# A change to a kernel

A Trainium2 kernel in raw Bass. Each change is traced through the code before it is run; then its result is given, and at the end why.

## The inputs

From the reference program:

~~~python
D_MODEL = 1024
BATCH = 1
SEQ = 2048
DEPTH = 1
HEAD_DIM = 64
FOX_HEADS = 8
FOX_WIDTH = FOX_HEADS * HEAD_DIM
DIFF_HEADS = 4
DIFF_V_DIM = 2 * HEAD_DIM
DIFF_WIDTH = DIFF_HEADS * DIFF_V_DIM
DIFF_QK_WIDTH = DIFF_HEADS * 2 * HEAD_DIM
MIX_WIDTH = FOX_WIDTH + DIFF_WIDTH
D_FF = 4 * D_MODEL
Q_BLOCK = 128
RMS_EPS = 1e-6
FORGET_BIAS_INIT = 3.0
LAMBDA_INIT_STD = 0.1
IN_SPLITS = (FOX_WIDTH, FOX_WIDTH, FOX_WIDTH, FOX_HEADS, DIFF_QK_WIDTH, DIFF_QK_WIDTH, DIFF_WIDTH)
IN_COLS = sum(IN_SPLITS)
kernel_name = "hybrid_fox_diffattn_block"
_drawn_inputs = setup_inputs
def setup_inputs(seed: int = 0) -> dict:
    key = jax.random.key(seed)
    ks = jax.random.split(key, 16)
    f32 = jnp.float32
    def gain(k, n):
        return 1.0 + 0.02 * jax.random.normal(k, (DEPTH, n), f32)
    return {
        "x": jax.random.normal(ks[0], (BATCH, SEQ, D_MODEL), f32),
        "g_pre_mix": gain(ks[1], D_MODEL),
        "w_in": jax.random.normal(ks[2], (DEPTH, D_MODEL, IN_COLS), f32) * D_MODEL ** -0.5,
        "b_forget": FORGET_BIAS_INIT + 0.1 * jax.random.normal(ks[3], (DEPTH, FOX_HEADS), f32),
        "lambda_q1": LAMBDA_INIT_STD * jax.random.normal(ks[4], (DEPTH, HEAD_DIM), f32),
        "lambda_k1": LAMBDA_INIT_STD * jax.random.normal(ks[5], (DEPTH, HEAD_DIM), f32),
        "lambda_q2": LAMBDA_INIT_STD * jax.random.normal(ks[6], (DEPTH, HEAD_DIM), f32),
        "lambda_k2": LAMBDA_INIT_STD * jax.random.normal(ks[7], (DEPTH, HEAD_DIM), f32),
        "g_subln": gain(ks[8], DIFF_V_DIM),
        "w_out": jax.random.normal(ks[9], (DEPTH, MIX_WIDTH, D_MODEL), f32) * MIX_WIDTH ** -0.5,
        "g_post_mix": gain(ks[10], D_MODEL),
        "g_pre_mlp": gain(ks[11], D_MODEL),
        "w_up": jax.random.normal(ks[12], (DEPTH, D_MODEL, D_FF), f32) * D_MODEL ** -0.5,
        "w_down": jax.random.normal(ks[13], (DEPTH, D_FF, D_MODEL), f32) * D_FF ** -0.5,
        "g_post_mlp": gain(ks[14], D_MODEL),
    }
def setup_inputs(seed=0):
    import zlib
    import numpy as np
    out = dict(_drawn_inputs(seed))
    spreads = {}
    factors = {'b_forget': 23.312,
     'g_subln': 3.849,
     'g_post_mix': 10.567,
     'g_pre_mlp': 37.481,
     'g_post_mlp': 60.904}
    for name, (base, spread) in spreads.items():
        noise = np.random.default_rng([zlib.crc32(name.encode()), seed]).standard_normal(out[name].shape)
        drawn = base * np.exp(spread * noise) if base else spread * noise
        out[name] = __import__('jax').numpy.asarray(drawn.astype(out[name].dtype))
    for name, factor in factors.items():
        out[name] = (out[name] * factor).astype(out[name].dtype)
    return out
~~~

## The kernel

This version passes the check below. Parts that the changes do not touch are left out, as marked.

~~~python
from collections import defaultdict, namedtuple
from contextlib import ExitStack
import concourse.bass as bass
from concourse import mybir
F32 = mybir.dt.float32
F32R = mybir.dt.float32r
ALU = mybir.AluOpType
ACT = mybir.ActivationFunctionType
AX = mybir.AxisListType
P = 128
D = 1024
S = 2048
KT = D // P
RT = S // P
HD = 64
DFF = 4 * D
EPS = 1e-6
FOX_HEADS = 8
DIFF_HEADS = 4
LAM_INIT = 0.2
LOGIT_COL = 3 * FOX_HEADS * HD
FOX, DIFF = 0, 1
ROOT = D ** -0.5
MASKED = -float(2 ** 100)
def f32(ap):
    return ap.bitcast(F32)
class Room:
    def __init__(self, nc, ctx, stage):
        self.nc, self.ctx, self.stage = nc, ctx, stage
    def sb(self, name, shape, dt=F32):
        return self.ctx.enter_context(self.nc.sbuf_tensor(f"{self.stage}_{name}", shape, dt))
    def ps(self, name, shape):
        return self.ctx.enter_context(self.nc.psum_tensor(f"{self.stage}_{name}", shape, F32))
    def sem(self, name):
        return self.ctx.enter_context(self.nc.semaphore(f"{self.stage}_{name}"))
Job = namedtuple("Job", "what n rb bank out")
def projection_jobs():
    names = []
    for g in range(4):
        names += [("logit", 0, g), ("qk", 0, g), ("qk", 1, g)]
    for c in range(2, 16):
        for rb in range(4):
            names.append(("qk", c, rb))
            if (c, rb) == (4, 0):
                names.append(("carry", 0, 0))
        if c % 8 == 7:
            names += [("val", c // 8, t) for t in range(RT)]
    jobs, outs = [], 0
    for m, (what, n, rb) in enumerate(names):
        bank = m % 4 if m < 12 else m % 8
        jobs.append(Job(what, n, rb, bank, outs if what != "carry" else None))
        outs += what != "carry"
    return jobs
def weight_pieces():
    jobs = projection_jobs()
    last = {}
    for m, job in enumerate(jobs):
        last[job.what, job.n] = m
    pieces = [("qk", 0, -1), ("qk", 1, -1)]
    for half in range(2):
# ... lines 61 to 72 left out
def column_of(what, n):
    if what == "qk":
        return n * P if n < 8 else LOGIT_COL + FOX_HEADS + (n - 8) * P
# ... lines 76 to 82 stand in the diff
    XR = 3
    OR = 4
    logits = nc.dram_tensor("logits", [2, H, S], F32).ap()
    jobs = projection_jobs()
# ... lines 87 to 89 left out
    for m, job in enumerate(jobs):
        last_job[job.what, job.n] = m
    before = {}
    on_bank = {}
    for m, job in enumerate(jobs):
        before[m] = on_bank.get(job.bank)
        on_bank[job.bank] = m
    splits_after = defaultdict(list)
    for z, (_, _, m) in enumerate(pieces):
# ... lines 99 to 104 stand in the diff
        for n, part in enumerate(parts):
            sequence.append(part)
# ... lines 107 to 109 left out
    with ExitStack() as ctx:
        r = Room(nc, ctx, "pj")
        ident = r.sb("ident", [P, P])
        ss = r.sb("ss", [P, RT])
        ms = r.sb("ms", [P, RT])
# ... lines 115 to 126 stand in the diff
            xin = e_room.sb("xin", [P, XR, D])
            xn = e_room.sb("xn", [P, 2, D])
# ... lines 129 to 131 left out
            wl = e_room.sb("wl", [P, KT, 2 * H], F32R)
# ... lines 133 to 140 left out
        v_hi = r.sb("v_hi", [P, KT, 512], F32R)
        v_lo = r.sb("v_lo", [P, KT, 512], F32R)
# ... lines 143 to 151 left out
        h_hi_ready = r.sem("h_hi_ready")
        h_ready = r.sem("h_ready")
        wl_ready = r.sem("wl_ready")
        w_hi_ready = r.sem("w_hi_ready")
        w_ready = r.sem("w_ready")
# ... lines 157 to 165 stand in the diff
        gate_act = r.sem("gate_act")
        block = ctx.enter_context(nc.Block())
# ... lines 168 to 173 stand in the diff
            slot = out_sb[:, job.out % OR, :]
            if job.what == "qk":
                return slot[:, z * 512:(z + 1) * 512]
            width = 64 if job.n == FOX else P
            return slot.rearrange("p (g z c) -> p g z c", z=2, c=width)[:, :, z, :]
        def acc_view(job):
            bank = acc[:, job.bank, :]
# ... lines 181 to 185 left out
        def split_to(z):
# ... lines 187 to 189 left out
            cols = slice(n * P, (n + 1) * P)
            return v_hi[:, :, cols], v_lo[:, :, cols]
        @block.sync
        def _(sp):
# ... lines 194 to 216 left out
            for job in jobs:
                if job.what == "logit":
# ... lines 219 to 229 stand in the diff
                pool.wait_ge(ss_ready, t + 1)
                pool.tensor_tensor(ms[:, t:t + 1], ss[:, t:t + 1], eps[:, :], ALU.add).then_inc(rstd_step, 1)
                pool.wait_ge(rstd_step, 2 * t + 1)
                pool.tensor_tensor(rstd[:, t:t + 1], ms[:, t:t + 1], power[:, :], ALU.pow).then_inc(rstd_step, 1)
            def split_lo(z):
                hi, lo = split_to(z)
                pool.wait_ge(w_hi_ready, z + 1)
                pool.tensor_tensor(lo, raw[:, z % 2], f32(hi), ALU.subtract).then_inc(w_ready, 1)
# ... lines 238 to 243 left out
            pool.affine_select(out=ident[:, :], in_=ident[:, :], compare_op=ALU.not_equal, fill=1.0,
                               base=0, pattern=[[-1, P]], channel_multiplier=1).then_inc(const_ready, 1)
# ... lines 246 to 254 left out
            split_lo(0)
            scale_row(4)
# ... lines 257 to 262 stand in the diff
            pool.memset(negs[:, :], -1.0).then_inc(rows_ready, 1)
            pool.memset(zeros[:, :], 0.0).then_inc(rows_ready, 1)
# ... lines 265 to 268 left out
            pool.affine_select(out=tri[:, :], in_=ones[:, :], compare_op=ALU.is_gt, fill=0.0,
                               base=0, pattern=[[1, P]], channel_multiplier=-1).then_inc(rows_ready, 1)
            pool.wait_ge(rows_ready, 5 + D4)
            pool.affine_select(out=tri[:, :].rearrange("p (h s) -> p h s", s=SEGS),
                               in_=tri[:, :].rearrange("p (h s) -> p h s", s=SEGS), compare_op=ALU.is_ge,
                               fill=0.0, base=0, pattern=[[-SEGS, H], [0, SEGS]], channel_multiplier=1)\
# ... lines 275 to 278 left out
            for rows, k, src in ((q_rows, 1, zeros), (q_rows, 2, ones), (q_rows, 3, zeros),
                                 (k_rows, 0, negs), (k_rows, 1, zeros), (k_rows, 3, zeros)):
                pool.dma_start(segments(rows, H, H + D4, k), src[0:D4 * SEGS, :]).then_inc(rows_stored, 16)
            for rows, k, src in ((q_rows, 2, negs), (q_rows, 3, negs), (k_rows, 0, ones), (k_rows, 1, ones)):
                pool.dma_start(segments(rows, 0, H, k), src[:, :]).then_inc(rows_stored, 16)
            for piece in range(2, len(pieces)):
                if pieces[piece][0] == "val0" and pieces[piece][1] == 0:
                    for k, src, step in ((0, c_hi, GATES - 1), (1, c_lo, GATES)):
                        pool.wait_ge(gate_step, step)
# ... lines 288 to 293 stand in the diff
            def square(t):
                act.wait_ge(x_loaded[t % XR], 16 * (t // XR + 1))
# ... lines 296 to 310 left out
            def store(job):
                act.wait_ge(evacuated, jobs.index(job) + 1)
                src = f32(out_sb[:, job.out % OR, :])
# ... lines 314 to 316 left out
                elif job.what == "qk":
                    act.dma_start(qk[job.n, :, :, job.rb * 512:(job.rb + 1) * 512].rearrange("z p n -> p z n"),
                                  src.rearrange("p (z n) -> p z n", z=2)).then_inc(stored[job.out % OR], 16)
                else:
                    act.dma_start(vals[job.n, :, job.rb * P:(job.rb + 1) * P, :].rearrange("i p c -> p i c"),
                                  src.rearrange("p (i c) -> p i c", c=256)).then_inc(stored[job.out % OR], 16)
# ... lines 323 to 325 left out
            act.activation(wl[:, :, 0:H], wl_raw[:, :, :], ACT.Copy).then_inc(wl_ready, 1)
            waiting = None
# ... lines 328 to 334 stand in the diff
                        split_hi(m - 2)
                    continue
# ... lines 337 to 339 left out
                if job.out is not None:
                    if job.what != "logit":
                        act.wait_ge(multiplied, m + 1)
                        if job.out >= OR:
                            act.wait_ge(stored[job.out % OR], 16 * (job.out // OR))
                        act.activation(out_view(job, 0), acc_view(job), ACT.Copy, scale=scale_of(job))\
                            .then_inc(out_hi, 1)
                    if waiting is not None:
                        store(waiting)
                    waiting = job
# ... lines 350 to 355 stand in the diff
                for z in splits_after[m]:
                    split_hi(z)
            store(waiting)
        @block.vector
        def _(dve):
            def normalise(t):
# ... lines 362 to 364 left out
                dve.scalar_tensor_tensor(out=xn[:, t % 2, :], in0=xin[:, t % XR, :], scalar=rstd[:, t:t + 1],
                                         in1=gain[:, :], op0=ALU.mult, op1=ALU.mult).then_inc(xn_ready, 1)
# ... lines 367 to 372 left out
            for t in range(2):
                normalise(t)
# ... lines 375 to 382 stand in the diff
                if hi < KT:
                    continue
                job = jobs[m]
                if job.what == "logit":
                    dve.wait_ge(multiplied, m + 1)
                    if job.out >= OR:
                        dve.wait_ge(stored[job.out % OR], 16 * (job.out // OR))
# ... lines 390 to 419 left out
                if m == carry_job - 4:
                    dve.wait_ge(gate_act, 2)
                    link(dve.tensor_tensor(t1[:, :], t1[:, :], lw[:, :], ALU.subtract))
                    link(dve.scalar_tensor_tensor(out=t1[:, :], in0=z[:, :], scalar=0.0, in1=t1[:, :],
# ... lines 424 to 429 stand in the diff
            for what, m, lo, hi in sequence:
                if what == "flip":
                    pe.wait_ge(xn_ready, m + 1)
                    if m > 1:
                        pe.wait_ge(h_ready, m - 1)
# ... lines 435 to 439 left out
                if lo == 0:
                    if before[m] is not None:
                        pe.wait_ge(evacuated, before[m] + 1)
# ... lines 443 to 475 stand in the diff
PROB_COLUMNS = 141 * 128
PRING = 4
TRING = 3
# ... lines 479 to 485 left out
def attention_blocks():
    blocks, qb = [], 0
    for u in range(8):
        kind, i = u % 2, u // 2
        order = (0, 1, 2, 3) if kind == FOX else (1, 3, 2, 0)
        for J in order:
            for s in range(2 if kind == FOX else 1):
                blocks.append(Block(len(blocks), kind, i, J, s, u, qb))
            qb += 1
    return blocks
def attention_scores(blocks):
    scores = []
# ... lines 498 to 515 left out
    places, former, owner, at = {}, {}, [None] * (PROB_COLUMNS // P), 0
# ... lines 517 to 527 left out
    def __init__(self):
        self.steps, self.number, self.lines = [], {}, {}
    def step(self, what, arg, engine, holds, urgency, after=(), result=None, line=None):
# ... lines 531 to 533 left out
        after = [self.number[a] for a in after if a is not None]
# ... lines 535 to 540 left out
        for n, (_, _, _, _, _, _, after, ahead) in enumerate(self.steps):
# ... lines 542 to 580 left out
def attention_steps(blocks, scores, turns):
# ... lines 582 to 586 left out
    for sc in scores:
# ... lines 588 to 599 left out
    def load(what, arg, urgency, after=()):
        holds = 0.6 if what == "load_v" else 2.6
        if (what, arg) not in loaded:
# ... lines 603 to 605 left out
        held = u - (2 if p < 2 else 1)
        user, last = ("score", last_score) if what == "load_k" else ("pv", last_pv)
        load(what, (u, p), urgency, [(user, last[held, p])] if held >= 0 else ())
    def variance(b, urgency):
        before = diffs.index(b) - 1
# ... lines 611 to 617 left out
        pair = pairs[q]
# ... lines 619 to 635 left out
    for b in blocks:
        ahead, mine, fox = by_block[b.n], turns_of[b.n], b.kind == FOX
        load("load_q", q_blocks[b.qb], b.n - 2, [("score", last_q[b.qb - 2])] if b.qb >= 2 else ())
        for k, sc in enumerate(ahead):
# ... lines 640 to 704 left out
        elif b.s == 1:
            due.append(["spread", b.qb, SPREAD_LAG])
        if b is blocks[-1]:
# ... lines 708 to 714 stand in the diff
    steps = attention_steps(blocks, scores, turns)
    places, former = probability_columns(blocks)
    pairs = [[b for b in blocks if b.qb == q] for q in range(blocks[-1].qb + 1)]
# ... lines 718 to 721 left out
    for what, arg in steps:
        if what in ("turn", "var", "spread"):
# ... lines 724 to 732 left out
    for sc in scores:
# ... lines 734 to 741 left out
    def k_slot(u, p):
        return 2 * (u % 2) + p if p < 2 else 2 + p
    def k_value(u, p, fox, diff):
        return sum(fox if w % 2 == FOX else diff for w in range(u + 1) if k_slot(w, p) == k_slot(u, p))
    def q_value(b):
        return sum(64 if w.kind == FOX else 80 for w in {v.qb: v for v in blocks}.values()
# ... lines 748 to 771 stand in the diff
        corr = r.sb("corr", [P, SETS, 4, 2])
        total = r.sb("total", [P, SETS, 4, 2])
        factor = r.sb("factor", [P, SETS, 4, 2])
        row = r.sb("row", [P, 2, 4])
# ... lines 776 to 796 stand in the diff
        corrected = r.sem("corrected")
# ... lines 798 to 812 left out
        o_pow = r.sem("o_pow")
# ... lines 814 to 818 left out
        def tile1(sc):
            return probs1[:, tile_no[sc.b, sc.a] % 2, sc.lo:sc.lo + sc.width]
        def wait_mixed(eng, b, a):
# ... lines 822 to 868 stand in the diff
                    if held >= 0:
                        sp.wait_ge(p_used, max(t.n for t in turns if blocks[t.b].u == held and t.j // 4 == p) + 1)
                    sp.dma_start(f32(v_sb[:, k_slot(u, p)]),
                                 vals[u % 2, u // 2, 512 * p:512 * p + 512, :].rearrange("(t k) c -> k t c", k=P))\
                      .then_inc(v_loaded[k_slot(u, p)], 16)
                elif what == "store":
                    q, first = arg, pairs[arg][0]
                    sp.wait_ge(x_free, ring_at["spread", q] + 1)
                    sp.dma_start(mixT[first.i + (0 if first.kind == FOX else 4), :, 512 * first.J:512 * first.J + 512],
                                 o_sb[:, q % ORING, :]).then_inc(o_stored[q % ORING], 16)
            for s in range(ORING):
# ... lines 880 to 896 stand in the diff
                ins.then_inc(row_step, 1)
                pool.wait_ge(row_step, steps_done[0])
            for what, arg in steps:
                if what == "fix":
                    n, a = arg
                    low = probs[:, places[n, a]:places[n, a] + 1024]
                    first, second = (sc for sc in scores if (sc.b, sc.a) == arg and side(sc) == 0)
# ... lines 904 to 907 left out
                elif what == "mix" and arg[1] not in DVE_TILES:
# ... lines 909 to 911 left out
                    base = mix_done[arg]
# ... lines 913 to 932 left out
                elif what == "rows":
                    b, par = arg, arg.n % SETS
                    if b.kind == FOX:
# ... lines 936 to 938 left out
                        if b.qb >= 2:
                            pool.wait_ge(x_ready, ring_at["spread", b.qb - 2] + 1)
                        if last_score[b.n].parts == 2:
                            pool.wait_ge(corrected, top_no[last_score[b.n].g] + 1)
                            row_link(pool.tensor_tensor(total[:, par, :, 0], rsum[:, par, :, 0, 0],
                                                        corr[:, par, :, 0], ALU.mult))
                            row_link(pool.tensor_tensor(total[:, par, :, 0], total[:, par, :, 0],
                                                        rsum[:, par, :, 0, 1], ALU.add))
# ... lines 947 to 953 stand in the diff
                        d = diff_no[b.n]
                        sums = total[:, par, :, 0] if last_score[b.n].parts == 2 else rsum[:, par, :, 0, 0]
                        pool.wait_ge(chained, chain_done[b.n, 0])
                        if d >= 4:
                            pool.wait_ge(x_free, ring_at["var", diffs[d - 4]] + 1)
                        pool.tensor_tensor(squares[:, d % 4, :], sums, sums, ALU.mult).then_inc(squared, 1)
                elif what == "o_pow":
                    q = arg.qb
# ... lines 962 to 977 stand in the diff
                    act.wait_ge(topped, top_no[sc.g] + 1)
                    act.activation(corr[:, par, sc.a, s:s + 1], nmax[:, par, sc.a, s, 0:1], ACT.Exp, scale=-1.0,
# ... lines 980 to 1007 left out
                elif what == "o_half":
# ... lines 1009 to 1012 left out
                    act.activation(o_half[:, :], ps_o[64:P, :], ACT.Copy).then_inc(o_half_ready, 1)
                elif what == "o_sq":
                    d = diff_no[arg.n]
                    act.wait_ge(p_used, last_turn[arg.n].n + 1)
                    if d:
                        act.wait_ge(x_ready, ring_at["var", diffs[d - 1]] + 1)
# ... lines 1019 to 1039 stand in the diff
                ins.then_inc(chained, 1)
                if needed:
                    dve.wait_ge(chained, links[0])
            for what, arg in steps:
                if what == "max":
                    sc, par, s = arg, arg.b % SETS, side(arg)
                    dve.wait_ge(scored, sc.g + 1)
# ... lines 1047 to 1109 left out
                elif what == "o_var":
# ... lines 1111 to 1113 left out
                    if d:
                        dve.wait_ge(o_pow, d)
                    dve.scalar_tensor_tensor(out=var[:, :], in0=squares[:, d % 4, :], scalar=EPS,
# ... lines 1117 to 1123 stand in the diff
                seen.add(key)
                return new
            for what, arg in steps:
                if what == "score":
# ... lines 1128 to 1135 left out
                    for lo in range(sc.lo, sc.lo + sc.width, 512):
                        p = lo // 512
                        if first_use(("k", b.u, p)):
                            pe.wait_ge(k_loaded[k_slot(b.u, p)], k_value(b.u, p, 64, 80))
                        width = min(512, sc.lo + sc.width - lo)
                        chunks.append((k_slot(b.u, p), width, lo - sc.lo))
                    for slot, width, at in chunks:
# ... lines 1143 to 1149 stand in the diff
                                         k1[:, slot, sc.s, 0:width], start=False, stop=True)
                    last.then_inc(scored, 1)
# ... lines 1152 to 1188 left out
                elif what == "var":
                    at = ring_at["var", arg]
# ... lines 1191 to 1197 stand in the diff
                    q, at, first = arg, ring_at["spread", arg], pairs[arg][0]
                    if first.kind == FOX:
                        pe.wait_ge(summed, fox_no[pairs[q][1].n] + 1)
                    else:
                        pe.wait_ge(o_pow, diff_no[first.n] + 1)
                    pe.wait_ge(x_free, at - TRING + 1)
# ... lines 1204 to 1210 left out
def mix_out(nc, mixT, w_out, x, g_post_mix, g_pre_mlp, x2, h2T, rows_hi, rows_lo):
    with ExitStack() as ctx:
        r = Room(nc, ctx, "mo")
        w_hi = r.sb("w_hi", [P, KT, D], F32R)
        w_lo = r.sb("w_lo", [P, KT, D], F32R)
# ... lines 1216 to 1221 left out
        h_hi = r.sb("h_hi", [P, 2, KT, P], F32R)
        h_lo = r.sb("h_lo", [P, 2, KT, P], F32R)
        g_post = r.sb("g_post", [P, D])
        g_pre = r.sb("g_pre", [P, D])
        ident = r.sb("ident", [P, P])
# ... lines 1227 to 1230 left out
        acc = r.ps("acc", [P, 2, D])
# ... lines 1232 to 1241 left out
        multiplied = r.sem("multiplied")
# ... lines 1243 to 1247 left out
        h_hi_ready = r.sem("h_hi_ready")
        h_ready = r.sem("h_ready")
# ... lines 1250 to 1428 left out
def mlp(nc, h_hi, h_lo, h2T, w_up, w_down, x2, g_post_mlp, out):
# ... lines 1430 to 1434 left out
    RB = SW // 512
    UB = FT * RB
    YB = ST * D // 512
    XS = 4
# ... lines 1439 to 1479 left out
        stored = [r.sem(f"stored{s}") for s in range(XS)]
# ... lines 1481 to 1758 left out
def hybrid_block(nc, x, g_pre_mix, w_in, b_forget, lambda_q1, lambda_k1, lambda_q2, lambda_k2,
                 g_subln, w_out, g_post_mix, g_pre_mlp, w_up, w_down, g_post_mlp, out):
    qk = nc.dram_tensor("qk", [16, 2, P, S], F32).ap()
    vals = nc.dram_tensor("vals", [2, 4, S, 256], F32).ap()
    q_rows = nc.dram_tensor("q_rows", [4, FOX_HEADS + DIFF_HEADS, S], F32).ap()
    k_rows = nc.dram_tensor("k_rows", [4, FOX_HEADS + DIFF_HEADS, S], F32).ap()
# ... lines 1765 to 1772 stand in the diff
        rows_lo = r.sb("rows_lo", [P, KT, S // 2], F32R)
        mix_out(nc, mixT, w_out, x, g_post_mix, g_pre_mlp, x2, h2T, rows_hi, rows_lo)
# ... lines 1775 to 1792 left out
~~~

## The check

Each version is built for the chip and then run in the instruction-level simulator with its race detector on. The run must end, and the outputs must be finite and agree with the reference within bounds. A version can fail by a data race, a semaphore race, a deadlock, NaN or inf, wrong values, a read of memory that it has not written, or a refusal by the build. The simulator fills memory that was never written with NaN and refuses most reads of bytes that still belong to an earlier tile. The race detector takes semaphore waits and drains, with what follows from them, as order. Queue order serves between TensorE's matmuls and transposes, except in the row-tile case below; on another engine it does not order a compute instruction's write after an earlier compute instruction's read, whatever the distance. It also counts as data races, when nothing orders them, two engines on one PSUM bank and 32-partition quadrant, reads included; two matmuls from different row tiles of one tiling mode into one bank and quadrant; and two Pool instructions in which different Q7 cores both read or both write the same 16 partitions, the cores being counted from each operand's start partition. A wait on an engine's compute instruction covers its earlier compute instructions. Most reads of SBUF or PSUM bytes last written under another tensor's name are refused, padding included.

## Change 1, to the kernel above

~~~diff
--- before.py
+++ after.py
@@ -76,7 +76,54 @@
     if what == "val0":
         return 1024 + n * P
     return LOGIT_COL + FOX_HEADS + 1024 + n * P
-def project(nc, x, g_pre_mix, w_in, b_forget, qk, vals, q_rows, k_rows):
+class Lasting:
+    def __init__(self, nc, ctx):
+        with ExitStack() as first:
+            r = Room(nc, first, "pj")
+            self.out_sb = r.sb("out_sb", [P, 4, 1024], F32R)
+            self.h_early = r.sb("h_early", [P, 2, KT, S // 2], F32R)
+        r = Room(nc, ctx, "at")
+        self.p_hi = r.sb("p_hi", [P, 4, 512], F32R)
+        self.p_lo = r.sb("p_lo", [P, 4, 512], F32R)
+        self.q1 = r.sb("q1", [P, 2, 2, 512], F32R)
+        self.q2 = r.sb("q2", [P, 2, 2, 512], F32R)
+        self.k1 = r.sb("k1", [P, 6, 2, 512], F32R)
+        self.k2 = r.sb("k2", [P, 6, 2, 512], F32R)
+        self.ident_r = r.sb("ident_r", [P, P], F32R)
+        self.mask_q = r.sb("mask_q", [P, P], F32R)
+        self.mean = r.sb("mean", [P, 1])
+        self.half_power = r.sb("half_power", [P, 4])
+        self.inverse = r.sb("inverse", [P, 4])
+        self.lam_s = r.sb("lam_s", [P, 4])
+        self.nlam = r.sb("nlam", [P, 1])
+        self.gsub = r.sb("gsub", [P, 1])
+        self.stored = [r.sem(f"stored{s}") for s in range(4)]
+        self.rows_stored = r.sem("rows_stored")
+        self.q_loaded = [r.sem(f"q_loaded{n}") for n in range(2)]
+        self.k_loaded = [r.sem(f"k_loaded{n}") for n in range(6)]
+def load_query(sp, b, keep, qk, q_rows):
+    n, cols = b.qb % 2, slice(512 * b.J, 512 * b.J + 512)
+    src = qk[(0 if b.kind == FOX else 8) + b.i, :, :, cols].rearrange("z (s r) n -> z r s n", s=2)
+    sp.dma_start(f32(keep.q1[0:64, n]), src[0]).then_inc(keep.q_loaded[n], 16)
+    sp.dma_start(f32(keep.q1[64:P, n]), src[1]).then_inc(keep.q_loaded[n], 16)
+    sp.dma_start(f32(keep.q2[64:P, n]), src[0]).then_inc(keep.q_loaded[n], 16)
+    if b.kind == FOX:
+        sp.dma_start(f32(keep.q2[0:4, n]), q_rows[:, 2 * b.i:2 * b.i + 2, cols]).then_inc(keep.q_loaded[n], 16)
+    else:
+        for s in range(2):
+            sp.dma_start(f32(keep.q2[0:4, n, s]), q_rows[:, FOX_HEADS + b.i, cols]).then_inc(keep.q_loaded[n], 16)
+def load_keys(sp, u, p, n, keep, qk, k_rows):
+    kind, i, cols = u % 2, u // 2, slice(512 * p, 512 * p + 512)
+    src = qk[(4 if kind == FOX else 12) + i, :, :, cols].rearrange("z (s r) n -> z r s n", s=2)
+    sp.dma_start(f32(keep.k1[0:64, n]), src[0]).then_inc(keep.k_loaded[n], 16)
+    sp.dma_start(f32(keep.k1[64:P, n]), src[0]).then_inc(keep.k_loaded[n], 16)
+    sp.dma_start(f32(keep.k2[64:P, n]), src[1]).then_inc(keep.k_loaded[n], 16)
+    if kind == FOX:
+        sp.dma_start(f32(keep.k2[0:4, n]), k_rows[:, 2 * i:2 * i + 2, cols]).then_inc(keep.k_loaded[n], 16)
+    else:
+        for s in range(2):
+            sp.dma_start(f32(keep.k2[0:4, n, s]), k_rows[:, FOX_HEADS + i, cols]).then_inc(keep.k_loaded[n], 16)
+def project(nc, keep, x, g_pre_mix, w_in, b_forget, lams, g_subln, qk, vals, q_rows, k_rows):
     H, D4 = FOX_HEADS, DIFF_HEADS
     SEGS = P // H
     SEG = S // SEGS
@@ -99,6 +146,10 @@
         splits_after[m].append(z)
     hi_no = {m: sum(1 for job in jobs[:m + 1] if job.what in ("qk", "val")) for m in range(len(jobs))}
     carry_job = next(m for m, job in enumerate(jobs) if job.what == "carry")
+    early_done = next(m for m, job in enumerate(jobs) if job.what == "val" and job.n == DIFF and job.rb == RT // 2 - 1)
+    blocks = attention_blocks()
+    early_queries = [next(b for b in blocks if b.qb == q) for q in range(2)]
+    out_sb, stored, rows_stored = keep.out_sb, keep.stored, keep.rows_stored
     sequence = [("flip", t, 0, 0) for t in range(4)]
     for g in range(4):
         parts = [("job", 3 * g, 0, KT)] + [("job", 3 * g + n, lo, lo + 4) for n in (1, 2) for lo in (0, 4)]
@@ -115,12 +166,11 @@
         rstd = r.sb("rstd", [P, RT])
         power = r.sb("power", [P, 1])
         eps = r.sb("eps", [P, 1])
-        h_hi = r.sb("h_hi", [P, KT, S], F32R)
-        h_lo = r.sb("h_lo", [P, KT, S], F32R)
+        h_late = r.sb("h_late", [P, 2, KT, S // 2], F32R)
         raw = r.sb("raw", [P, 2, KT, P])
         w_hi = r.sb("w_hi", [P, 2, KT, P], F32R)
         w_lo = r.sb("w_lo", [P, 2, KT, P], F32R)
-        out_sb = r.sb("out_sb", [P, OR, 1024], F32R)
+        lam_in = r.sb("lam_in", [P, 4, HD])
         acc = r.ps("acc", [P, 8, 512])
         with ExitStack() as early:
             e_room = Room(nc, early, "pje")
@@ -157,9 +207,12 @@
         multiplied = r.sem("multiplied")
         out_hi = r.sem("out_hi")
         evacuated = r.sem("evacuated")
-        stored = [r.sem(f"stored{s}") for s in range(OR)]
         rows_ready = r.sem("rows_ready")
-        rows_stored = r.sem("rows_stored")
+        const_loaded = r.sem("const_loaded")
+        const_pool = r.sem("const_pool")
+        const_dve = r.sem("const_dve")
+        const_act = r.sem("const_act")
+        cleared = r.sem("cleared")
         b_loaded = r.sem("b_loaded")
         z_loaded = r.sem("z_loaded")
         gate_step = r.sem("gate_step")
@@ -168,6 +221,10 @@
         w_v = w_in.rearrange("o (t p) c -> p (o t) c", p=P)
         ROWS = 16 * 16
         GATES = 13
+        def held(z, row, rows):
+            half = keep.h_early if row < S // 2 else h_late
+            at = row % (S // 2)
+            return half[:, z, :, at:at + rows]
         def pair(t):
             return acc[:, 4 + 2 * (t % 2):6 + 2 * (t % 2), :].rearrange("p b (k r) -> p (b k) r", r=P)
         def out_view(job, z):
@@ -219,11 +276,22 @@
                     sp.wait_ge(stored[job.out % OR], 16 * (job.out // OR + 1))
             for n, dst in enumerate((z, z2)):
                 sp.dma_start(dst[:, :], logits[n].rearrange("h (s j) -> (h s) j", j=SEG)).then_inc(z_loaded, 16)
+            for n, v in enumerate(lams):
+                sp.dma_start(lam_in[:, n, :], v[0:1, :].to_broadcast([P, HD])).then_inc(const_loaded, 16)
+            sp.dma_start(keep.gsub[:, :], g_subln.rearrange("o d -> d o")).then_inc(const_loaded, 16)
             for piece in range(4, len(pieces)):
                 load_piece(piece)
-            for s in range(OR):
-                sp.wait_ge(stored[s], 16 * sum(1 for job in jobs if job.out is not None and job.out % OR == s))
+            for job in jobs:
+                if job.what == "qk" and job.n in (0, 4):
+                    sp.wait_ge(stored[job.out % OR], 16 * (job.out // OR + 1))
             sp.wait_ge(rows_stored, ROWS)
+            sp.wait_ge(multiplied, early_done + 1)
+            sp.wait_ge(cleared, 1)
+            load_query(sp, early_queries[0], keep, qk, q_rows)
+            sp.wait_ge(cleared, 2)
+            load_keys(sp, 0, 0, 0, keep, qk, k_rows)
+            load_query(sp, early_queries[1], keep, qk, q_rows)
+            load_keys(sp, 0, 1, 1, keep, qk, k_rows)
         @block.gpsimd
         def _(pool):
             def scale_row(t):
@@ -257,6 +325,15 @@
             split_lo(1)
             for t in range(5, RT):
                 scale_row(t)
+            for t in (keep.ident_r, keep.mask_q):
+                pool.memset(f32(t[:, :]), 0.0).then_inc(const_pool, 1)
+            pool.memset(keep.mean[:, :], 1.0 / P).then_inc(const_pool, 1)
+            pool.memset(keep.half_power[:, :], -0.5).then_inc(const_pool, 1)
+            pool.memset(keep.inverse[:, :], -1.0).then_inc(const_pool, 1)
+            pool.wait_ge(const_pool, 2)
+            for t, op, fill in ((keep.ident_r, ALU.not_equal, 1.0), (keep.mask_q, ALU.is_ge, MASKED)):
+                pool.affine_select(out=t[:, :], in_=f32(t[:, :]), compare_op=op, fill=fill,
+                                   base=0, pattern=[[-1, P]], channel_multiplier=1).then_inc(const_pool, 1)
             pool.iota(pos[:, :], pattern=[[1, SEG]], base=0, channel_multiplier=SEG,
                       allow_small_or_imprecise_dtypes=True).then_inc(rows_ready, 1)
             pool.memset(ones[:, :], 1.0).then_inc(rows_ready, 1)
@@ -288,6 +365,9 @@
                         pool.dma_start(segments(q_rows, 0, H, k), f32(src[:, :])).then_inc(rows_stored, 16)
                         pool.dma_start(segments(k_rows, 0, H, k + 2), f32(src[:, :])).then_inc(rows_stored, 16)
                 split_lo(piece)
+            pool.wait_ge(multiplied, early_done + 1)
+            pool.memset(f32(keep.q2[0:64, :, :, :]), 0.0).then_inc(cleared, 1)
+            pool.memset(f32(keep.k2[0:64, :, :, :]), 0.0).then_inc(cleared, 1)
         @block.scalar
         def _(act):
             act.preload_act_table_set("natural_log_exp_and_others")
@@ -328,7 +408,7 @@
             for what, m, lo, hi in sequence:
                 if what == "flip":
                     act.wait_ge(flipped, m + 1)
-                    act.activation(h_hi[:, :, bass.ts(m, P)], pair(m), ACT.Copy).then_inc(h_hi_ready, 1)
+                    act.activation(held(0, m * P, P), pair(m), ACT.Copy).then_inc(h_hi_ready, 1)
                     if m + 3 < RT:
                         square(m + 3)
                     if m in (2, 3):
@@ -350,6 +430,9 @@
                 if m == carry_job - 7:
                     act.wait_ge(gate_step, 3)
                     act.activation(e[:, :], az[:, :], ACT.Exp, scale=-1.0).then_inc(gate_act, 1)
+                if m == carry_job + 4:
+                    act.wait_ge(const_dve, 2)
+                    act.activation(keep.lam_s[:, 2:4], keep.lam_s[:, 0:2], ACT.Exp).then_inc(const_act, 1)
                 if m == carry_job - 5:
                     act.wait_ge(gate_step, 4)
                     act.activation(lw[:, :], w[:, :], ACT.Ln).then_inc(gate_act, 1)
@@ -375,8 +458,8 @@
             for what, m, lo, hi in sequence:
                 if what == "flip":
                     dve.wait_ge(h_hi_ready, m + 1)
-                    dve.tensor_tensor(h_lo[:, :, bass.ts(m, P)], pair(m), f32(h_hi[:, :, bass.ts(m, P)]),
-                                      ALU.subtract).then_inc(h_ready, 1)
+                    dve.tensor_tensor(held(1, m * P, P), pair(m), f32(held(0, m * P, P)), ALU.subtract)\
+                       .then_inc(h_ready, 1)
                     if m + 2 < RT:
                         normalise(m + 2)
                     continue
@@ -424,6 +507,23 @@
                                                   op0=ALU.min, op1=ALU.add))
                     dve.wait_ge(rows_ready, 6 + D4)
                     link(dve.tensor_tensor_scan(c[:, :], t1[:, :], zeros[:, :], 0.0, ALU.add, ALU.add))
+                if m == carry_job + 2:
+                    dve.wait_ge(const_pool, 7)
+                    dve.wait_ge(const_loaded, 80)
+                    lam_v = lam_in[:, :, :].rearrange("p (a b) d -> p a b d", b=2)
+                    dve.tensor_tensor(lam_v[:, :, 0, :], lam_v[:, :, 0, :], lam_v[:, :, 1, :], ALU.mult)\
+                       .then_inc(const_dve, 1)
+                    dve.wait_ge(const_dve, 1)
+                    dve.tensor_reduce(keep.lam_s[:, 0:2], lam_v[:, :, 0, :], AX.X, ALU.add).then_inc(const_dve, 1)
+                if m == carry_job + 6:
+                    dve.wait_ge(const_act, 1)
+                    dve.tensor_tensor(keep.nlam[:, :], keep.lam_s[:, 3:4], keep.lam_s[:, 2:3], ALU.subtract)\
+                       .then_inc(const_dve, 1)
+                    dve.wait_ge(const_dve, 3)
+                    dve.tensor_scalar(keep.nlam[:, :], keep.nlam[:, :], LAM_INIT, None, ALU.subtract)\
+                       .then_inc(const_dve, 1)
+                    dve.tensor_scalar(keep.gsub[:, :], keep.gsub[:, :], 1.0 - LAM_INIT, None, ALU.mult)\
+                       .then_inc(const_dve, 1)
         @block.tensor
         def _(pe):
             pe.wait_ge(const_ready, 4)
@@ -443,33 +543,32 @@
                     elif m >= 12:
                         pe.wait_ge(h_ready, RT)
                 if job.what == "logit":
-                    rows = slice(job.rb * 512, (job.rb + 1) * 512)
+                    h_hi, h_lo = (held(z, job.rb * 512, 512) for z in range(2))
                     pe.wait_ge(wl_ready, 2)
                     pe.wait_ge(h_ready, 4 * job.rb + 4)
                     for k in range(KT):
-                        pe.matmul(acc[0:2 * H, job.bank, :], wl[:, k, :], h_hi[:, k, rows], start=(k == 0),
-                                  stop=False)
-                        last = pe.matmul(acc[0:2 * H, job.bank, :], wl[:, k, :], h_lo[:, k, rows],
+                        pe.matmul(acc[0:2 * H, job.bank, :], wl[:, k, :], h_hi[:, k], start=(k == 0), stop=False)
+                        last = pe.matmul(acc[0:2 * H, job.bank, :], wl[:, k, :], h_lo[:, k],
                                          start=False, stop=(k == KT - 1))
                 elif job.what == "carry":
                     pe.wait_ge(gate_step, GATES - 3)
                     last = pe.matmul(acc[:, job.bank, 0:1], tri[:, :], c[:, SEG - 1:SEG], start=True, stop=True)
                 elif job.what == "qk":
-                    rows = slice(job.rb * 512, (job.rb + 1) * 512)
+                    h_hi, h_lo = (held(z, job.rb * 512, 512) for z in range(2))
                     s = job.n % 2
                     pe.wait_ge(w_ready, piece_at["qk", job.n] + 1)
                     for k in range(lo, hi):
-                        pe.matmul(acc[:, job.bank, :], w_hi[:, s, k], h_hi[:, k, rows], start=(k == 0), stop=False)
-                        pe.matmul(acc[:, job.bank, :], w_hi[:, s, k], h_lo[:, k, rows], start=False, stop=False)
-                        last = pe.matmul(acc[:, job.bank, :], w_lo[:, s, k], h_hi[:, k, rows],
+                        pe.matmul(acc[:, job.bank, :], w_hi[:, s, k], h_hi[:, k], start=(k == 0), stop=False)
+                        pe.matmul(acc[:, job.bank, :], w_hi[:, s, k], h_lo[:, k], start=False, stop=False)
+                        last = pe.matmul(acc[:, job.bank, :], w_lo[:, s, k], h_hi[:, k],
                                          start=False, stop=(k == KT - 1))
                 else:
-                    rows = bass.ts(job.rb, P)
+                    h_hi, h_lo = (held(z, job.rb * P, P) for z in range(2))
                     pe.wait_ge(w_ready, piece_at[f"val{job.n}", 3] + 1)
                     for k in range(KT):
-                        pe.matmul(acc[:, job.bank, :], h_hi[:, k, rows], v_hi[:, k, :], start=(k == 0), stop=False)
-                        pe.matmul(acc[:, job.bank, :], h_lo[:, k, rows], v_hi[:, k, :], start=False, stop=False)
-                        last = pe.matmul(acc[:, job.bank, :], h_hi[:, k, rows], v_lo[:, k, :],
+                        pe.matmul(acc[:, job.bank, :], h_hi[:, k], v_hi[:, k, :], start=(k == 0), stop=False)
+                        pe.matmul(acc[:, job.bank, :], h_lo[:, k], v_hi[:, k, :], start=False, stop=False)
+                        last = pe.matmul(acc[:, job.bank, :], h_hi[:, k], v_lo[:, k, :],
                                          start=False, stop=(k == KT - 1))
                 if hi == KT:
                     last.then_inc(multiplied, 1)
@@ -708,7 +807,7 @@
             while due:
                 advance(end, True)
     return walk.order()
-def attend(nc, qk, vals, q_rows, k_rows, lams, g_subln, mixT):
+def attend(nc, keep, qk, vals, q_rows, k_rows, mixT):
     blocks = attention_blocks()
     scores = attention_scores(blocks)
     turns = attention_turns(blocks)
@@ -748,24 +847,16 @@
                    if w.qb <= b.qb and w.qb % 2 == b.qb % 2)
     with ExitStack() as ctx:
         r = Room(nc, ctx, "at")
-        k1 = r.sb("k1", [P, 6, 2, 512], F32R)
-        k2 = r.sb("k2", [P, 6, 2, 512], F32R)
-        q1 = r.sb("q1", [P, 2, 2, 512], F32R)
-        q2 = r.sb("q2", [P, 2, 2, 512], F32R)
+        k1, k2, q1, q2, p_hi, p_lo = keep.k1, keep.k2, keep.q1, keep.q2, keep.p_hi, keep.p_lo
+        k_loaded, q_loaded = keep.k_loaded, keep.q_loaded
+        ident_r, nlam, gsub = keep.ident_r, keep.nlam, keep.gsub
+        ident = f32(ident_r[:, :])
         v_sb = r.sb("v_sb", [P, 6, 4, 256], F32R)
         probs = r.sb("probs", [P, PROB_COLUMNS])
         probs1 = r.sb("probs1", [P, 2, S])
-        p_hi = r.sb("p_hi", [P, PRING, 512], F32R)
-        p_lo = r.sb("p_lo", [P, PRING, 512], F32R)
         o_sb = r.sb("o_sb", [P, ORING, 512])
         o_half = r.sb("o_half", [64, 512])
         o_sq = r.sb("o_sq", [P, 512])
-        ident_r = r.sb("ident_r", [P, P], F32R)
-        ident = f32(ident_r[:, :])
-        mask_q = r.sb("mask_q", [P, P], F32R)
-        mean = r.sb("mean", [P, 1])
-        half_power = r.sb("half_power", [P, 4])
-        inverse = r.sb("inverse", [P, 4])
         nmax = r.sb("nmax", [P, SETS, 4, 2, 2])
         rsum = r.sb("rsum", [P, SETS, 4, 2, 2])
         top = r.sb("top", [P, SETS, 4, 2])
@@ -776,21 +867,10 @@
         wide = r.sb("wide", [P, 2, 4, 2, 64])
         squares = r.sb("squares", [P, 4, 4])
         var = r.sb("var", [P, 4])
-        lam_s = r.sb("lam_s", [P, 4])
-        nlam = r.sb("nlam", [P, 1])
-        gsub = r.sb("gsub", [P, 1])
-        made = o_sq[:, 0:2 * P].rearrange("p (a n) -> p a n", n=P)
-        lam_in = o_sq[:, 2 * P:4 * P].rearrange("p (a d) -> p a d", d=HD)
         ps_s = r.ps("ps_s", [P, 2, 1024])
         ps_t = r.ps("ps_t", [P, TRING, 512])
         ps_o = r.ps("ps_o", [P, 512])
-        const_loaded = r.sem("const_loaded")
-        const_pool = r.sem("const_pool")
-        const_dve = r.sem("const_dve")
-        const_act = r.sem("const_act")
-        k_loaded = [r.sem(f"k_loaded{n}") for n in range(6)]
         v_loaded = [r.sem(f"v_loaded{n}") for n in range(6)]
-        q_loaded = [r.sem(f"q_loaded{n}") for n in range(2)]
         scored = r.sem("scored")
         maxed = r.sem("maxed")
         topped = r.sem("topped")
@@ -822,47 +902,26 @@
             eng.wait_ge(mixed_dve if a in DVE_TILES else mixed, mix_done[b, a])
         def side(sc):
             return 0 if blocks[sc.b].kind == FOX else sc.s
+        outs = 96 + 32 + 4
+        def wait_projected(eng):
+            for s in range(4):
+                eng.wait_ge(keep.stored[s], 16 * ((outs + 3 - s) // 4))
         @block.sync
         def _(sp):
+            wait_projected(sp)
             for what, arg in steps:
                 if what == "load_k":
                     u, p = arg
-                    kind, i, n = u % 2, u // 2, k_slot(u, p)
                     held = u - (2 if p < 2 else 1)
                     if held >= 0:
                         sp.wait_ge(scored, max(sc.g for sc in scores if blocks[sc.b].u == held
                                                and sc.lo < 512 * (p + 1) and sc.lo + sc.width > 512 * p) + 1)
-                    else:
-                        sp.wait_ge(const_pool, 2)
-                    cols = slice(512 * p, 512 * p + 512)
-                    src = qk[(4 if kind == FOX else 12) + i, :, :, cols].rearrange("z (s r) n -> z r s n", s=2)
-                    sp.dma_start(f32(k1[0:64, n]), src[0]).then_inc(k_loaded[n], 16)
-                    sp.dma_start(f32(k1[64:P, n]), src[0]).then_inc(k_loaded[n], 16)
-                    sp.dma_start(f32(k2[64:P, n]), src[1]).then_inc(k_loaded[n], 16)
-                    if kind == FOX:
-                        sp.dma_start(f32(k2[0:4, n]), k_rows[:, 2 * i:2 * i + 2, cols]).then_inc(k_loaded[n], 16)
-                    else:
-                        for s in range(2):
-                            sp.dma_start(f32(k2[0:4, n, s]), k_rows[:, FOX_HEADS + i, cols])\
-                              .then_inc(k_loaded[n], 16)
+                    if u or p >= 2:
+                        load_keys(sp, u, p, k_slot(u, p), keep, qk, k_rows)
                 elif what == "load_q":
-                    b, n = arg, arg.qb % 2
-                    if b.qb >= 2:
-                        sp.wait_ge(scored, max(sc.g for sc in scores if blocks[sc.b].qb == b.qb - 2) + 1)
-                    else:
-                        sp.wait_ge(const_pool, 1)
-                    cols = slice(512 * b.J, 512 * b.J + 512)
-                    src = qk[(0 if b.kind == FOX else 8) + b.i, :, :, cols].rearrange("z (s r) n -> z r s n", s=2)
-                    sp.dma_start(f32(q1[0:64, n]), src[0]).then_inc(q_loaded[n], 16)
-                    sp.dma_start(f32(q1[64:P, n]), src[1]).then_inc(q_loaded[n], 16)
-                    sp.dma_start(f32(q2[64:P, n]), src[0]).then_inc(q_loaded[n], 16)
-                    if b.kind == FOX:
-                        sp.dma_start(f32(q2[0:4, n]), q_rows[:, 2 * b.i:2 * b.i + 2, cols])\
-                          .then_inc(q_loaded[n], 16)
-                    else:
-                        for s in range(2):
-                            sp.dma_start(f32(q2[0:4, n, s]), q_rows[:, FOX_HEADS + b.i, cols])\
-                              .then_inc(q_loaded[n], 16)
+                    if arg.qb >= 2:
+                        sp.wait_ge(scored, max(sc.g for sc in scores if blocks[sc.b].qb == arg.qb - 2) + 1)
+                        load_query(sp, arg, keep, qk, q_rows)
                 elif what == "load_v":
                     u, p = arg
                     held = u - (2 if p < 2 else 1)
@@ -880,17 +939,6 @@
                 sp.wait_ge(o_stored[s], 16 * ((len(pairs) + ORING - 1 - s) // ORING))
         @block.gpsimd
         def _(pool):
-            pool.memset(f32(q2[0:64, :, :, :]), 0.0).then_inc(const_pool, 1)
-            pool.memset(f32(k2[0:64, :, :, :]), 0.0).then_inc(const_pool, 1)
-            pool.memset(made[:, :, :], 0.0).then_inc(const_pool, 1)
-            pool.memset(mean[:, :], 1.0 / P).then_inc(const_pool, 1)
-            pool.memset(half_power[:, :], -0.5).then_inc(const_pool, 1)
-            pool.memset(inverse[:, :], -1.0).then_inc(const_pool, 1)
-            pool.wait_ge(const_pool, 6)
-            pool.affine_select(out=made[:, 0, :], in_=made[:, 0, :], compare_op=ALU.not_equal, fill=1.0,
-                               base=0, pattern=[[-1, P]], channel_multiplier=1).then_inc(const_pool, 1)
-            pool.affine_select(out=made[:, 1, :], in_=made[:, 1, :], compare_op=ALU.is_ge, fill=MASKED,
-                               base=0, pattern=[[-1, P]], channel_multiplier=1).then_inc(const_pool, 1)
             steps_done = [0]
             def row_link(ins):
                 steps_done[0] += 1
@@ -947,7 +995,7 @@
                             sums = total[:, par, :, 0]
                         else:
                             sums = rsum[:, par, :, 0, 0]
-                        row_link(pool.tensor_tensor(row[:, b.qb % 2, :], sums, inverse[:, :], ALU.pow))
+                        row_link(pool.tensor_tensor(row[:, b.qb % 2, :], sums, keep.inverse[:, :], ALU.pow))
                         pool.tensor_copy(wide[:, b.qb % 2, :, b.s, :],
                                          row[:, b.qb % 2, :].unsqueeze(2).to_broadcast([P, 4, 64])).then_inc(summed, 1)
                     else:
@@ -962,16 +1010,10 @@
                     pool.wait_ge(x_free, ring_at["var", arg] + 1)
                     if q >= 2:
                         pool.wait_ge(x_ready, ring_at["spread", q - 2] + 1)
-                    pool.tensor_tensor(row[:, q % 2, :], var[:, :], half_power[:, :], ALU.pow).then_inc(o_pow, 1)
+                    pool.tensor_tensor(row[:, q % 2, :], var[:, :], keep.half_power[:, :], ALU.pow).then_inc(o_pow, 1)
         @block.scalar
         def _(act):
-            for n, v in enumerate(lams):
-                act.wait_ge(const_pool, 3)
-                act.dma_start(lam_in[:, n, :], v[0:1, :].to_broadcast([P, HD])).then_inc(const_loaded, 16)
-            act.dma_start(gsub[:, :], g_subln.rearrange("o d -> d o")).then_inc(const_loaded, 16)
-            act.preload_act_table_set("natural_log_exp_and_others")
-            act.wait_ge(const_dve, 4)
-            act.activation(lam_s[:, 2:4], lam_s[:, 0:2], ACT.Exp).then_inc(const_act, 1)
+            wait_projected(act)
             for what, arg in steps:
                 if what == "corr":
                     sc, par, s = arg, arg.b % SETS, side(arg)
@@ -1019,21 +1061,6 @@
                     act.activation(o_sq[:, :], ps_o[:, :], ACT.Square).then_inc(o_squared, 1)
         @block.vector
         def _(dve):
-            dve.wait_ge(const_pool, 8)
-            for n, t in enumerate((ident_r, mask_q)):
-                dve.tensor_copy(t[:, :], made[:, n, :]).then_inc(const_dve, 1)
-            dve.wait_ge(const_loaded, 80)
-            lam_v = lam_in[:, :, :].rearrange("p (a b) d -> p a b d", b=2)
-            dve.tensor_tensor(lam_v[:, :, 0, :], lam_v[:, :, 0, :], lam_v[:, :, 1, :], ALU.mult)\
-               .then_inc(const_dve, 1)
-            dve.wait_ge(const_dve, 3)
-            dve.tensor_reduce(lam_s[:, 0:2], lam_v[:, :, 0, :], AX.X, ALU.add).then_inc(const_dve, 1)
-            dve.wait_ge(const_act, 1)
-            dve.tensor_tensor(nlam[:, :], lam_s[:, 3:4], lam_s[:, 2:3], ALU.subtract).then_inc(const_dve, 1)
-            dve.wait_ge(const_dve, 5)
-            dve.tensor_scalar(nlam[:, :], nlam[:, :], LAM_INIT, None, ALU.subtract).then_inc(const_dve, 1)
-            dve.tensor_scalar(gsub[:, :], gsub[:, :], 1.0 - LAM_INIT, None, ALU.mult).then_inc(const_dve, 1)
-            dve.wait_ge(const_dve, 7)
             links = [0]
             def link(ins, needed=True):
                 links[0] += 1
@@ -1117,7 +1144,6 @@
                                              in1=ps_t[:, at % TRING, 0:4], op0=ALU.mult, op1=ALU.add).then_inc(x_free, 1)
         @block.tensor
         def _(pe):
-            pe.wait_ge(const_dve, 2)
             seen = set()
             def first_use(key):
                 new = key not in seen
@@ -1143,7 +1169,7 @@
                         pe.matmul(ps_s[:, sc.g % 2, at:at + width], q2[:, n, sc.s, q], k2[:, slot, sc.s, 0:width],
                                   start=True, stop=False)
                     if sc.part == sc.parts - 1:
-                        pe.matmul(ps_s[:, sc.g % 2, sc.width - P:sc.width], ident_r[:, :], mask_q[:, :],
+                        pe.matmul(ps_s[:, sc.g % 2, sc.width - P:sc.width], ident_r[:, :], keep.mask_q[:, :],
                                   start=False, stop=False)
                     for slot, width, at in chunks:
                         last = pe.matmul(ps_s[:, sc.g % 2, at:at + width], q1[:, n, sc.s, q],
@@ -1191,7 +1217,7 @@
                     pe.wait_ge(o_squared, diff_no[arg.n] + 1)
                     pe.wait_ge(x_free, at - TRING + 1)
                     for a in range(4):
-                        last = pe.matmul(ps_t[:, at % TRING, a:a + 1], o_sq[:, a * P:(a + 1) * P], mean[:, :],
+                        last = pe.matmul(ps_t[:, at % TRING, a:a + 1], o_sq[:, a * P:(a + 1) * P], keep.mean[:, :],
                                          start=True, stop=True)
                     last.then_inc(x_ready, 1)
                 elif what == "spread":
@@ -1765,8 +1791,11 @@
     mixT = nc.dram_tensor("mixT", [KT, P, S], F32).ap()
     x2 = nc.dram_tensor("x2", [S, D], F32).ap()
     h2T = nc.dram_tensor("h2T", [2, KT, P, S // 2], F32).ap()
-    project(nc, x, g_pre_mix, w_in, b_forget, qk, vals, q_rows, k_rows)
-    attend(nc, qk, vals, q_rows, k_rows, (lambda_q1, lambda_k1, lambda_q2, lambda_k2), g_subln, mixT)
+    with ExitStack() as ctx:
+        keep = Lasting(nc, ctx)
+        project(nc, keep, x, g_pre_mix, w_in, b_forget, (lambda_q1, lambda_k1, lambda_q2, lambda_k2), g_subln,
+                qk, vals, q_rows, k_rows)
+        attend(nc, keep, qk, vals, q_rows, k_rows, mixT)
     with ExitStack() as ctx:
         r = Room(nc, ctx, "h2")
         rows_hi = r.sb("rows_hi", [P, KT, S // 2], F32R)
~~~

### Trace

1. The hunks, in order.
 - New class `Lasting`: `out_sb` and `h_early` are made on an inner stack that closes. Then come `p_hi`, `p_lo`, `q1`, `q2`, `k1`, `k2`, six kinds of constants, `stored` x4, `rows_stored`, `q_loaded` x2 and `k_loaded` x6.
 - `load_query` and `load_keys`: the old attend DMAs as functions.
 - `project` signature; `early_done`, `early_queries`, aliases for `out_sb`, `stored`, `rows_stored`.
 - `h_hi`/`h_lo` become `h_early` + `h_late`; `lam_in` added.
 - Semaphores `const_*` and `cleared` move in; `held` picks the half.
 - SP: five constant loads; the final waits narrowed; four early loads.
 - Pool: constants made in project; two memsets at the end.
 - ACT: flips through `held`; an Exp at `carry_job + 4`.
 - DVE: `h_lo` through `held`; lambda work at `carry_job + 2` and `+ 6`.
 - PE: matmul operands through `held`.
 - `attend`: names from `keep`; constants and their waits removed; `wait_projected` on SP and ACT; early loads skipped.
 - Top level: one stack around both stages.

2. Overlay in `Lasting`. Per partition `out_sb` is 4*1024*4 = 16384 bytes and `h_early` is 2*8*1024*4 = 65536. After the inner stack closes, `p_hi` + `p_lo` are 8192 + 8192 = 16384, `q1` + `q2` are 8192 + 8192, and `k1` + `k2` are 24576 + 24576. The last four total 65536. If the freed range is reused from its start, `p_*` lie on `out_sb` and `q*`, `k*` lie on `h_early`. The constants start after 81920 bytes, so they overlie neither. Project's own tensors come after them. The overlay is exact.

3. Space in project. Before, `h_hi`, `h_lo` and `out_sb` took 144 KiB; now 80 KiB of shared range and 64 KiB of `h_late` take the same. Added are two 512-byte squares, some small vectors and `lam_in` at 1024 bytes, about 2 KiB. The rest of the rooms is left out, so no total can be formed; the growth is small.

4. Can a load or memset hit `h_early` while it is still read? `held` returns `h_early` for rows below 1024. The jobs end with the 16 `val` DIFF tiles; `early_done` is rb = 7, rows 896 to 1023. Tiles 8 to 15 read `h_late`. Nothing later reads `h_early`. Pool has `pool.wait_ge(multiplied, early_done + 1)` before the memsets, and SP has the same wait before its loads. A flip of ACT and DVE finishes before PE's `h_ready` waits, so those accesses lie behind `multiplied` as well. Closed by that wait.

5. The zero rows against the DMAs. `load_query` writes `q2[0:4]` and `q2[64:P]` after `cleared` 1; `load_keys` writes `k2` after `cleared` 2. The memsets are in that order on Pool. The slots: u = 0, p = 0 and 1 give `k_slot` 0 and 1, matching the literals; qb 0 and 1 give query slots 0 and 1. Both are FOX with i = 0, so the sources are `qk[0]` and `qk[4]`, which `job.n in (0, 4)` covers, with `rows_stored` for the rows. Attend skips exactly qb < 2 and u = 0, p < 2, so each load happens once and `k_value`/`q_value` stay right.

6. Constants. Five `const_pool` memsets and two selects give 7. `pool.wait_ge(const_pool, 2)` covers the two squares the selects read, since Pool increments its own semaphore in program order. Both selects write F32R on Pool, as `split_lo` also does for `lo`. `const_loaded` reaches 5*16 = 80, matching the DVE wait.

7. Is there a cycle in the lambda work? DVE at `carry_job + 2` brings `const_dve` to 2 and needs SP loads issued before piece 4 and Pool memsets placed ahead of the row work. ACT at `carry_job + 4` waits for 2 and gives `const_act` 1. DVE at `+ 6` takes it, then adds 3, waits for 3, and goes on. Each wait between ACT and DVE points at an earlier job on the other engine, so there is no cycle here. The Exp uses the set that project preloads.

8. PE operands. `held(z, row, 512)` has rows 0, 512, 1024, 1536; the halves meet at 1024, so no 512-row block straddles them. `h_hi[:, k]` has shape [P, 512] for qk and [P, 128] for val, as before. Both `h_hi` and `h_lo` are unpacked from a two-item generator. Closed.

9. `wait_projected` replaces the narrowed end waits of project. The lines:
 `outs = 96 + 32 + 4`
 `eng.wait_ge(keep.stored[s], 16 * ((outs + 3 - s) // 4))`.
 With outs = 132: s = 0 gives 135 // 4 = 33, s = 1 gives 134 // 4 = 33, s = 2 gives 133 // 4 = 33, s = 3 gives 132 // 4 = 33. Each slot is asked for 16*33 = 528. Does `projection_jobs` give 132 outputs?

10. Count of `names`. The first loop runs g = 0..3 and adds one logit and two qk each: 4 logit, 8 qk. The second runs c = 2..15, 14 values, with 4 rb each: 56 qk, and one carry at (4, 0). At c = 7 and c = 15, 16 val each: 32 val. So qk is 8 + 56 = 64, val 32, logit 4: 100 outputs. `outs += what != "carry"` skips the carry. Job outputs are numbered 0 to 99, so each slot gets 25 jobs.

11. How far does `stored` climb? `store` gives a qk or a val job one DMA with `.then_inc(stored[job.out % OR], 16)`. The logit line is left out, but the removed wait of the passing code asked for 16 * (jobs in the slot) = 400, and the per-job waits `16 * (job.out // OR + 1)` agree with one increment of 16 per job. Logit jobs are only 4 in all; even an extra DMA for each could not supply 8 more per slot. The `stored` list of `mlp` is another object in a later stage. `keep.stored` is made fresh and no printed line of attend increments it. The 96 would fit 24 qk columns; the code has 16, and 64 would be the right term.

12. Consequence. The Trainium skill's page on DMA says that an issuing sequencer does the waiting and that a DMA's full completion adds 16. So slot 0 stops at 400 and `sp.wait_ge(keep.stored[0], 528)` never passes. It is the first instruction of SP in attend; ACT's first is the same. `load_v` and all later loads are never issued, ACT never reaches its first step, and PE, DVE and Pool starve on them. No other engine releases either wait.

13. Remaining places. Removed `pe.wait_ge(const_dve, 2)` and its fellows leave PE reading `ident_r` and `keep.mask_q` in a later block; what orders the end of a Block is not printed. `p_hi` over `out_sb` would be written after all stores, since ACT stands behind `wait_projected`. Neither comes before the stall.

14. Weighing. Project traces clean: overlay, early loads and constants each have their wait. The wait for 528 against 400 is certain on every schedule and is met at the top of attend. The forecast is a hang there.

Verdict before the run: it deadlocks (chance of passing: 3 in 100).

### Result

The version deadlocked.

~~~text
DeadlockException: Deadlock detected!
simulate(): machine quiescent with 54 timeline(s) still parked — deadlock:
  core 0 I-11127: parked on SemWait { wait: SyncWait { sync_type: semaphore, id: 153, ant_name: Some("at_exped"), wait_mode: sem_ge_imm, wait_value: Some(1), wait_reg: None }, receive_overhead_ns: 29 }
  core 0 I-11148
~~~

## Trying a fix

Steps 9 to 12 found this. I-11127 wants `at_exped` (id 153) at 1, likely an ACT signal, while ACT sits at 528 against 400; the message is cut after I-11148. The repair must count outputs from `projection_jobs`; 64 for 96 would also do, but could drift.

~~~diff
--- before.py
+++ after.py
@@ -903,5 +903,5 @@
         def side(sc):
             return 0 if blocks[sc.b].kind == FOX else sc.s
-        outs = 96 + 32 + 4
+        outs = sum(job.out is not None for job in projection_jobs())
         def wait_projected(eng):
             for s in range(4):
~~~

With 100 outputs each slot is asked for 25 completions, 400, which the stores supply, so SP and ACT pass their first waits. Space does not change. What the stall hid is the rest of attend: the overlay of `p_hi` on `out_sb`, and constants such as `keep.mean` and `nlam` read across the end of the Block. Steps 2 and 4 to 6 cover most of that, and the end of the Block likely orders the constants, so a pass is likely. Chance of passing: 88 in 100.

The patched version passed the check.

The pass confirms that the total of 132 was the fault and that no second one stood behind it in the simulator; the patched version was not run on a chip. It cures the fault and gives up nothing: every store is still covered, with no added order. "The repair must count outputs from `projection_jobs`" is too strong, since any total of 100 serves. That `at_exped` is ACT's signal was a guess at left-out lines.

## Why change 1 failed

A wait for a threshold above the sum of all increments that can reach its semaphore is never met; the rule follows from the code. Before the change, the end of project took each slot's count from `jobs` itself, so the threshold could not part from the stores. A chip would hang too (not run); the Trainium skill's page on debugging hangs lists unsatisfiable semaphore waits as a cause.

The trace in hindsight. The forecast of a hang was right. Steps 9 to 12 decided it, and recounted, these hold.

Step 1 is false in "six kinds of constants": `Lasting` makes eight, `ident_r`, `mask_q`, `mean`, `half_power`, `inverse`, `lam_s`, `nlam` and `gsub`. It also has `cleared` move in, but that semaphore is new. Nothing later rests on either.

Step 13 is too strong in "Neither comes before the stall". In the printed lines the first scores of PE wait only for `k_loaded`, which the early loads of project raise, so PE can read `ident_r` and `keep.mask_q` while SP and ACT are stalled; lines 1128 to 1135, which may hold further waits, are left out.

Step 2 rested on an assumed reuse of the freed range, step 11 on the left-out logit store, and step 13 on left-out writers of `p_hi` and the unprinted end of a Block. The patched version keeps the overlay, the early loads and the removal of the `const_dve` waits from attend, so its pass shows, for the simulator only, that none of them makes a fault; it does not show where the tensors lie. The trace named no second fault, and the run showed none.

To carry over. When a change writes a new threshold for a wait, add up the increments that its semaphore can receive, from the code that emits them, and compare the two. A hand-written total of jobs is one place where they can part.
